# A change to a kernel

A Trainium2 kernel in Tile. Each change is traced through the code before it is run; then its result is given, and at the end why.

## The inputs

From the reference program:

~~~python
D_MODEL = 1024
BATCH = 1
SEQ = 1024
DEPTH = 1
DEC_BATCH = 8
DEC_SEQ = 8
PAST_LEN = 8192
PAGE_SIZE = 128
BRANCH_W = D_MODEL // 2
N_BRANCH = 4
HG_HEADS = 4
HG_DK = BRANCH_W // HG_HEADS
HG_DV = BRANCH_W // HG_HEADS
HG_CHUNK = 32
RW_HEAD = 64
RW_HEADS = BRANCH_W // RW_HEAD
RW_W_RANK = 64
RW_A_RANK = 64
RW_G_RANK = 128
RW_DECAY_SCALE = 0.606531
RW_GN_EPS = 64e-5
CF_WIDTH = 31
LRU_BLOCKS = 8
LRU_BW = BRANCH_W // LRU_BLOCKS
LRU_CONV = 4
LRU_C = 8.0
MLP_HIDDEN = 4 * D_MODEL
EPS = 1e-6
HG_COLS = 4 * BRANCH_W
RW_COLS = 3 * BRANCH_W + RW_W_RANK + RW_A_RANK + RW_G_RANK
CF_COLS = 2 * BRANCH_W
LRU_COLS = 2 * BRANCH_W
IN_COLS = HG_COLS + RW_COLS + CF_COLS + LRU_COLS
kernel_name = "hgrn2_rwkv7_conformer_rglru_parallel_decoder_step"
~~~

The reference program's inputs, by name, type and shape:

~~~text
x_prompt: float32 [1, 1024, 1024]
x_sample: float32 [8, 8, 1024]
state_hgrn: float32 [1, 8, 4, 128, 128]
state_rwkv: float32 [1, 8, 8, 64, 64]
state_rwkv_shift: float32 [1, 8, 1792]
state_conv: float32 [1, 8, 30, 512]
state_lru_h: float32 [1, 8, 512]
state_lru_conv: float32 [1, 8, 3, 512]
c_prompt: float32 [1, 1024]
c_sample: float32 [8, 1024]
ada_w: float32 [1, 1024, 6144]
ada_b: float32 [1, 6144]
norm_mix_g: float32 [1, 1024]
norm_mlp_g: float32 [1, 1024]
norm_final_g: float32 [1024]
w_in: float32 [1, 1024, 5888]
hg_lower: float32 [1, 512]
hg_norm_g: float32 [1, 512]
rw_mu: float32 [1, 1792]
rw_w0: float32 [1, 512]
rw_w_up: float32 [1, 64, 512]
rw_a0: float32 [1, 512]
rw_a_up: float32 [1, 64, 512]
rw_g_up: float32 [1, 128, 512]
rw_k_k: float32 [1, 512]
rw_k_a: float32 [1, 512]
rw_r_k: float32 [1, 512]
rw_ln_g: float32 [1, 512]
rw_ln_b: float32 [1, 512]
cf_dw: float32 [1, 31, 512]
cf_dw_b: float32 [1, 512]
cf_ln_g: float32 [1, 512]
cf_ln_b: float32 [1, 512]
lru_conv_w: float32 [1, 4, 512]
lru_conv_b: float32 [1, 512]
lru_wa: float32 [1, 8, 64, 64]
lru_ba: float32 [1, 512]
lru_wx: float32 [1, 8, 64, 64]
lru_bx: float32 [1, 512]
lru_lambda: float32 [1, 512]
w_branch: float32 [1, 4, 512, 1024]
w_gate: float32 [1, 1024, 4096]
b_gate: float32 [1, 4096]
w_out: float32 [1, 1024, 1024]
w_mlp1: float32 [1, 1024, 4096]
w_mlp2: float32 [1, 4096, 1024]
~~~

## The kernel

This version passes the check below. Parts that the changes do not touch are left out, as marked.

~~~python
from contextlib import ExitStack, nullcontext
import numpy as np
import concourse.bass as bass
import concourse.tile as tile
from concourse import mybir
from concourse._compat import with_exitstack
F32 = mybir.dt.float32
F32R = mybir.dt.float32r
I32 = mybir.dt.int32
U8 = mybir.dt.uint8
AF = mybir.ActivationFunctionType
OP = mybir.AluOpType
PSUM = bass.MemoryType.PSUM
DRAM = bass.MemoryType.DRAM
T = 1024
NS = 8
TS = 8
NT = T + NS * TS
# ... lines 19 to 24 stand in the diff
LN_EPS = 1e-5
_PV = [("hg_lower", 4), ("hg_norm_g", 4), ("rw_mu", 14), ("rw_w0", 4), ("rw_a0", 4), ("rw_k_k", 4), ("rw_k_a", 4),
       ("rw_r_k", 4), ("rw_ln_g", 4), ("rw_ln_b", 4), ("cf_dw", 124), ("cf_dw_b", 4), ("cf_ln_g", 4), ("cf_ln_b", 4),
       ("lru_conv_w", 16), ("lru_conv_b", 4), ("lru_ba", 4), ("lru_bx", 4), ("lru_lambda", 4), ("norm_mix_g", 8),
       ("norm_mlp_g", 8), ("norm_final_g", 8), ("b_gate", 32), ("ada_b", 48)]
PV = {}
_o = 0
for _n, _k in _PV:
    PV[_n] = _o
    _o += _k
NPV = _o
_CV = [("ident", 128), ("blk", 128), ("maskp", 128), ("masks", 128), ("bm", 8), ("sel", 16)]
# ... lines 37 to 43 left out
def _consts():
    c = np.zeros((128, NCV), np.float32)
    p = np.arange(128)
    def put(name, a):
        c[:, CV[name][0]:CV[name][0] + a.shape[1]] = a
# ... lines 49 to 58 left out
    for n, h in enumerate(HLV):
# ... lines 60 to 66 left out
def s3(a):
    return a.rearrange("p (s t) -> p s t", t=8)
class Net:
    def __init__(self, ctx, tc, A):
        self.ctx, self.tc, self.nc, self.A = ctx, tc, tc.nc, A
        self.slots = list(range(13))
    def act(self, out, in_, func=AF.Copy, bias=0.0, scale=1.0):
        return self.nc.scalar.activation(out, in_, func, bias=bias, scale=scale)
    def tt(self, out, a, b, op):
        return self.nc.vector.tensor_tensor(out, a, b, op=op)
    def stt(self, out, a, s, b, op0, op1):
        return self.nc.vector.scalar_tensor_tensor(out, a, s, b, op0=op0, op1=op1)
    def mm(self, out, lhsT, rhs, start=True, stop=True):
        return self.nc.tensor.matmul(out, lhsT, rhs, start=start, stop=stop, skip_group_check=True)
    def p(self, name, j=0):
        o = PV[name] + j
        return self.pv[:, o:o + 1]
    def c(self, name, rows=slice(0, 128)):
        a, b = CV[name]
        return self.cv[rows, a:b]
    def flat(self, name, slot):
        return self.fp.tile([128, 1120], F32, name=name, tag=f"f{self.slots[slot]}", bufs=1)
    def flat_b(self, name):
        return self.gp.tile([128, 1120], F32, name=name, tag="g")
    def base_pools(self):
# ... lines 92 to 101 stand in the diff
        nc.scalar.dma_start(self.cv, self.A["cv"])
        nc.scalar.dma_start(self.pv, self.A["pv"])
        self.ones = self.kp.tile([128, 128], F32, name="ones")
        nc.vector.memset(self.ones, 1.0)
        self.epst = self.kp.tile([128, 4], F32, name="epst")
        for i, e in enumerate((EPS, GN_EPS, LN_EPS)):
            nc.vector.memset(self.epst[:, i:i + 1], e)
        self.eps, self.gneps, self.lneps = (self.epst[:, i:i + 1] for i in range(3))
    def pmt(self, name="m"):
        return self.pm.tile([128, 512], F32, name=name, tag="m")
    def pgt(self, name="g"):
        return self.pg.tile([128, 512], F32, name=name, tag="pg")
    def weights(self, ap, prio=True):
        with self.tc.high_priority(offset=PRIO) if prio else nullcontext():
# ... lines 116 to 121 stand in the diff
    def products(self, ps, n0, n, W, X, k0, kt, nk=4):
        hi, lo = W
        xh, xl = X
        for k in range(k0, k0 + nk):
            i = k % 4
            a, b = xh(k)[:, n0:n0 + n], xl(k)[:, n0:n0 + n]
            self.mm(ps[:, :n], hi[:, i, :], a, start=k == 0, stop=False)
            self.mm(ps[:, :n], lo[:, i, :], a, start=False, stop=False)
            self.mm(ps[:, :n], hi[:, i, :], b, start=False, stop=k == kt - 1)
    def gemm(self, ap, kt, X, evac, chunks=CHUNKS):
        pss = [None] * len(chunks)
        for k0 in range(0, kt, 4):
            W = self.weights(ap[:, k0:k0 + 4, :])
            for i, (n0, n) in enumerate(chunks):
                if k0 == 0:
                    pss[i] = self.pgt("pg")
                self.products(pss[i], n0, n, W, X, k0, kt)
# ... lines 139 to 153 stand in the diff
            for (n0, n), pp in zip(CHUNKS, pss):
                for ps, W, (_, evac) in zip(pp, Ws, items):
                    self.products(ps, n0, n, W[k // 4], X, k, 8, 2)
                    if k == 6:
                        with self.tc.high_priority(offset=PRIO):
                            evac(ps, n0, n)
    def proj(self, mt, evac):
        self.gemm(self.A["w_in"][mt], KB8, self.H, evac)
    def split(self, hi, lo, src):
        self.act(hi, src)
        self.tt(lo, src, hi.bitcast(F32), OP.subtract)
    def log_table(self, after=()):
# ... lines 166 to 169 left out
    def lnp(self, out, ps, scale, eps):
        self.act(out, ps, AF.Ln, bias=eps, scale=scale)
    def exph(self, out):
        return self.act(out, out, AF.Exp, scale=-0.5)
# ... lines 174 to 176 left out
    def ada_init(self):
        nc = self.nc
        self.cs = self.kp.tile([128, KB8, 32], F32, name="cs")
        nc.scalar.dma_start(self.cs, self.A["cT"])
        self.act(self.cs, self.cs, AF.Silu)
        self.mod = self.kp.tile([128, 48, 9], F32, name="mod")
    def ada_chunk(self, n, pool, pieces):
        self.ada_sums(n, self.ada_parts(n, pool, pieces))
    def ada_parts(self, n, pool, pieces, sums=None, psum=None):
        nc = self.nc
        ps = (psum or self.pgt)("ada")
        w = KB8 // pieces
        for q in range(pieces):
            st = pool()
            nc.sync.dma_start(st, self.A["ada"][n][:, w * q:w * q + w, :])
            for i in range(w):
                k = w * q + i
                g = k % 4
                self.mm(ps[32 * g:32 * g + 32, :], self.cs[:, k, :], st[:, i, :], start=k < 4, stop=k >= 4)
        part = (sums or pool)()[:, 0, :]
        self.act(part, ps)
        return part
    def ada_sums(self, n, part, psum=None):
        p2 = (psum or self.pgt)("ada2")
        for m in range(4):
            self.mm(p2[:, m * 16:m * 16 + 16], part[:, m * 128:m * 128 + 128], self.c("sel"), start=m == 0)
        p2 = p2[:, :64].rearrange("p (a b) -> p a b", b=16)
        for m, o, w in ((0, 2 * n, 2), (2, 8 + 2 * n, 2)) if n < 4 else ((0, 4 * n, 4),):
            b = PV["ada_b"] + o
            self.tt(self.mod[:, o:o + w, :], p2[:, m:m + w, 0:9],
                    self.pv[:, b:b + w].unsqueeze(2).to_broadcast([128, w, 9]), OP.add)
    def scale_from(self, g, sc, k0=0, n=8):
        m = self.mod[:, sc * 8 + k0:sc * 8 + k0 + n, :]
        g = PV[g] + k0
        self.stt(m, m, 1.0, self.pv[:, g:g + n].unsqueeze(2).to_broadcast([128, n, 9]), OP.add, OP.mult)
    def modp(self, i, kb):
        return self.mod[:, i * 8 + kb, 0:1]
    def mods(self, i, kb):
        return self.mod[:, i * 8 + kb, 1:9].unsqueeze(2).to_broadcast([128, 8, 8])
    def sumsq(self, acc, x, tmp):
        if tmp is None:
            self.act(acc, x, AF.Square)
        else:
            self.act(tmp, x, AF.Square)
            self.tt(acc, acc, tmp, OP.add)
    def rms_finish(self, acc, out, chunks=CHUNKS):
        for n0, n in chunks:
            ps = self.pmt("rms")
            self.mm(ps[:, :n], self.ones, acc[:, n0:n0 + n])
            self.lnp(out[:, n0:n0 + n], ps[:, :n], 1.0 / D, self.eps)
            self.exph(out[:, n0:n0 + n])
    def split_mod(self, t, u, sc, sh, kb, hi, lo):
        q = s3(u)
        self.tt(q, s3(t), self.mods(sc, kb), OP.mult)
        self.tt(q, q, self.mods(sh, kb), OP.add)
        self.split(hi, lo, u)
    def rw_init(self):
        nc = self.nc
        kp = self.kp1
        self.shin = kp.tile([128, 14, 8], F32, name="shin")
        nc.scalar.dma_start(self.shin, self.A["st_shift"])
        self.shout = kp.tile([128, 14, 9], F32, name="shout")
        self.rdv = kp.tile([128, 22], F32, name="rdv")
        o, a = PV["rw_mu"], PV["rw_k_a"]
        nc.vector.tensor_scalar(self.rdv[:, 0:14], self.pv[:, o:o + 14], -1.0, 1.0, op0=OP.mult, op1=OP.add)
        nc.vector.tensor_scalar(self.rdv[:, 14:18], self.pv[:, a:a + 4], -1.0, 1.0, op0=OP.mult, op1=OP.add)
        self.rst64 = kp.tile([128, NT], U8, name="rst64")
        self.rst128 = kp.tile([128, NT], U8, name="rst128")
# ... lines 245 to 253 left out
    def rw_shift(self, *jobs, Ws=None):
        items = []
        for mt, out in jobs:
            i = mt - 16
            edge = self.rp.tile([128, 2], F32, name="edge", bufs=4)
            def evac(ps, n0, n, i=i, out=out, edge=edge):
                e = min(n, T - n0)
                mu, c = self.p("rw_mu", i), CHUNKS.index((n0, n))
                self.act(out[:, n0:n0 + n], ps[:, :n], AF.Identity, scale=self.rdv[:, i:i + 1])
                self.act(edge[:, c:c + 1] if e == n else self.shout[:, i, 0:1], ps[:, e - 1:e])
                o = out[:, n0 + 1:n0 + e]
                self.stt(o, ps[:, :e - 1], mu, o, OP.mult, OP.add)
                if c:
                    o = out[:, n0:n0 + 1]
                    self.stt(o, edge[:, c - 1:c], mu, o, OP.mult, OP.add)
                if e < n:
                    x, o = s3(ps[:, e:n]), s3(out[:, T:NT])
                    self.act(self.shout[:, i, 1:9], x[:, :, 7])
                    self.stt(o[:, :, 1:8], x[:, :, 0:7], mu, o[:, :, 1:8], OP.mult, OP.add)
                    self.stt(o[:, :, 0], self.shin[:, i, :], mu, o[:, :, 0], OP.mult, OP.add)
# ... lines 274 to 281 left out
        self.rw_shift((28, wd), (29, gd), Ws=Ws)
# ... lines 283 to 286 left out
    def small_mm(self, lhsT, rhs, evac, pool=None):
        for n0, n in CHUNKS:
# ... lines 289 to 291 left out
    def rw_block(self, j):
# ... lines 293 to 298 left out
        def pair(name, slot):
            return [self.flat(name + "0", slot)[:, :1024].rearrange("p (c a t) -> p c a t", a=2, t=64),
                    self.flat(name + "1", slot + 1)[:, :1024].rearrange("p (c a t) -> p c a t", a=2, t=64),
                    self.rp.tile([128, 1, 2, 64], F32, name=name + "s")]
        def parts(x):
            return x[:, 0:512], x[:, 512:1024], x[:, 1024:NT]
# ... lines 305 to 354 left out
        Gt.append(self.rp.tile([128, 1, 2, 128], F32, name="Gs"))
# ... lines 356 to 359 left out
        for c in range(0, 17, 4):
            w = min(4, 17 - c)
            pss = [self.pmt("G") for _ in range(2)]
# ... lines 363 to 371 left out
            g, u0, u1 = c // 4, 2 * c, 2 * c + 2 * w
# ... lines 373 to 426 left out
        py = None
        Hs = (slice(0, 64), slice(64, 128))
        Zc = lambda c, h: Gc(c)[64:128, h, 0:64]
        for c in [16] + list(range(16)):
            G = Gc(c)
# ... lines 432 to 461 left out
            else:
                pu, px = self.pmt("pus"), self.pmt("px")
# ... lines 464 to 487 left out
            if c % 8 == 0:
                py = self.py.tile([128, 512], F32, name="pyr", tag="py")
# ... lines 490 to 541 left out
    def hg_block(self, h):
# ... lines 543 to 561 left out
        acc = self.hp.tile([128, 9, 32], F32, name="hacc")
# ... lines 563 to 580 left out
        ev, od = slice(0, NT, 2), slice(1, NT, 2)
# ... lines 582 to 584 left out
        for hs in (64, 32, 16, 8, 4, 2):
# ... lines 586 to 588 left out
            X = self.flat("X", {64: 3, 32: 12, 16: 7, 8: 3, 4: 12, 2: 7}[hs])
            lo, hi = slice(0, hs), slice(hs, 2 * hs)
# ... lines 591 to 602 left out
            elif hs == 32:
# ... lines 604 to 608 left out
                for g in range(2):
                    R = slice(64 * g, 64 * g + 32)
# ... lines 611 to 613 left out
        for g in range(4):
            R = slice(32 * g, 32 * g + 32)
# ... lines 616 to 628 left out
        for sl, L in ((slice(0, 1024), 128), (slice(1024, NT), 8)):
# ... lines 630 to 637 left out
        for c0 in (0, 4, 8):
# ... lines 639 to 659 left out
            if c0 < 8:
                pss = self.pmt("hs")
# ... lines 662 to 694 left out
        sqt = self.flat("hsq", 3)
# ... lines 696 to 698 left out
        last = self.exph(rs_[:, :NT])
# ... lines 700 to 704 left out
    def cf_block(self, j):
# ... lines 706 to 710 left out
        st = self.cp.tile([128, 8, 30], F32, name="cst")
# ... lines 712 to 724 left out
        acc = self.flat_b("cacc")
        accs = acc[:, T:NT].rearrange("p (s t) -> p s t", t=8)
# ... lines 727 to 733 left out
    def cf_norm(self):
        nc = self.nc
        X = []
# ... lines 737 to 741 left out
        for n0, n in CHUNKS:
# ... lines 743 to 748 left out
            for j in range(4):
                s = self.lp.tile([128, 364], F32, name="gst", bufs=2)[:, :n]
                self.act(s, X[j][:, n0:n0 + n], AF.Square)
                self.mm(ps[:, :n], self.ones, s, start=j == 0, stop=j == 3)
            if n0 == 0:
                self.log_table()
            self.lnp(rs_[:, n0:n0 + n], ps[:, :n], 1.0 / 512, self.lneps)
        self.exph(rs_[:, :NT])
        for j in range(4):
            x = X[j][:, :NT]
            self.tt(x, x, rs_[:, :NT], OP.mult)
            self.act(x, x, AF.Silu, scale=self.p("cf_ln_g", j), bias=self.p("cf_ln_b", j))
            nc.gpsimd.dma_start(self.ysc[2][j], x)
    def lru_init(self):
        nc = self.nc
        kp = self.kp1
        self.lh = kp.tile([128, 4, 8], F32, name="lh")
        nc.scalar.dma_start(self.lh, self.A["st_lruh"])
        self.lc = kp.tile([128, 4, 8, 3], F32, name="lc")
        nc.scalar.dma_start(self.lc, self.A["st_lruc"])
        self.lho = kp.tile([128, 4, 9], F32, name="lho")
        self.lco = kp.tile([128, 4, 9, 3], F32, name="lco")
        self.lsp = kp.tile([128, 24], F32, name="lsp")
# ... lines 772 to 776 left out
        self.act(e, e, AF.Exp, scale=-1.0)
        ts(z, e, 2.0, None, op0=OP.add)
# ... lines 779 to 782 left out
        for n in range(23, 0, -2):
            self.tt(s, s, z2, OP.mult)
            ts(s, s, 1.0 / n, None, op0=OP.add)
        self.tt(s, s, z, OP.mult)
        self.stt(s, s, 2.0, m, OP.mult, OP.add)
# ... lines 788 to 791 left out
    def lru_block(self, j):
        nc = self.nc
        rp = self.flat_b("lrp")
        rs = rp[:, 3 + T:3 + T + 88].rearrange("p (s t) -> p s t", t=11)
        nc.gpsimd.memset(rp[:, 0:3], 0.0)
        nc.gpsimd.tensor_copy(rs[:, :, 0:3], self.lc[:, j])
        def ev_x(ps, n0, n):
            e = min(n, T - n0)
            self.act(rp[:, 3 + n0:3 + n0 + e], ps[:, :e])
# ... lines 801 to 808 left out
        nc.gpsimd.tensor_copy(self.lco[:, j, 0, :], rp[:, T:T + 3])
# ... lines 810 to 813 left out
        self.act(xc[:, 0:T], rp[:, 0:T], AF.Identity, scale=w(0), bias=self.p("lru_conv_b", j))
        self.act(xcs, rs[:, :, 0:8], AF.Identity, scale=w(0), bias=self.p("lru_conv_b", j))
        for i in range(1, 4):
            self.stt(xc[:, 0:T], rp[:, i:i + T], w(i), xc[:, 0:T], OP.mult, OP.add)
            self.stt(xcs, rs[:, :, i:i + 8], w(i), xcs, OP.mult, OP.add)
        rg, ig = self.flat_b("lrg"), self.flat_b("lig")
        self.small_mm(lw[:, 1, :], xc, lambda ps, n0, n: self.act(
            ig[:, n0:n0 + n], ps[:, :n], AF.Sigmoid, bias=self.p("lru_bx", j)), self.pgt)
        self.small_mm(lw[:, 0, :], xc, lambda ps, n0, n: self.act(
            rg[:, n0:n0 + n], ps[:, :n], AF.Sigmoid, bias=self.p("lru_ba", j)), self.pgt)
        self.tt(ig[:, :NT], ig[:, :NT], xc[:, :NT], OP.mult)
        th = xc
        self.act(th[:, :NT], rg[:, :NT], AF.Tanh, scale=self.sp_8[:, j:j + 1])
        e2 = self.flat_b("le2")
        self.act(e2[:, :NT], rg[:, :NT], AF.Exp, scale=self.sp_n16[:, j:j + 1])
        at = rg
        self.act(at[:, :NT], rg[:, :NT], AF.Exp, scale=self.sp_n8[:, j:j + 1])
        self.stt(e2[:, :NT], e2[:, :NT], 1.0, th[:, :NT], OP.add, OP.mult)
# ... lines 832 to 834 left out
        b0 = e2[:, T:NT].rearrange("p (s t) -> p s t", t=8)[:, :, 0]
        t8 = self.lp.tile([128, 8], F32, name="t8")
        self.tt(t8, a0, self.lh[:, j], OP.mult)
        self.tt(b0, b0, t8, OP.add)
        nc.vector.memset(a0, 0.0)
        hs = ig
        nc.vector.tensor_tensor_scan(hs[:, :NT], at[:, :NT], e2[:, :NT], 0.0, op0=OP.mult, op1=OP.add)
        nc.gpsimd.tensor_copy(self.lho[:, j, 0:1], hs[:, T - 1:T])
        nc.gpsimd.tensor_copy(self.lho[:, j, 1:9], hs[:, T:NT].rearrange("p (s t) -> p s t", t=8)[:, :, 7])
        self.tt(hs[:, :NT], hs[:, :NT], gl[:, :NT], OP.mult)
        nc.gpsimd.dma_start(self.ysc[3][j], hs[:, :NT])
# ... lines 846 to 851 stand in the diff
def trunk_kernel(ctx: ExitStack, tc: tile.TileContext, A):
    nc = tc.nc
    net = Net(ctx, tc, A)
    net.base_pools()
    net.ysc = [[net.dp.tile([128, NT], F32, name=f"y{b}_{j}") for j in range(4)] for b in range(4)]
    net.csc = [net.dp.tile([128, NT], F32, name=f"c{j}") for j in range(4)]
    with tc.high_priority(offset=3 * PRIO):
        net.ada_init()
    hctx = ExitStack()
    hpool = hctx.enter_context(tc.tile_pool(name="hpool", bufs=1, reuse_waits="tile"))
    Hh = [hpool.tile([128, NT], F32R, name=f"Hh{k}") for k in range(KB8)]
    Hl = [hpool.tile([128, NT], F32R, name=f"Hl{k}") for k in range(KB8)]
    net.H = (lambda k: Hh[k], lambda k: Hl[k])
    with tc.tile_pool(name="p0", bufs=1) as p0:
        adap = lambda: p0.tile([128, 1, 512], F32, name="adaw", tag="adaw", bufs=16)
        sums = lambda: p0.tile([128, 1, 512], F32, name="adas", tag="adas", bufs=2)
        def modulate(i, k):
            n0, n = CHUNKS[i]
            e = min(n, T - n0)
            x = X[k][:, n0:n0 + n]
            t = p0.tile([128, 364], F32, name="t", tag="t", bufs=8)[:, :n]
            hi, lo = Hh[k][:, n0:n0 + n], Hl[k][:, n0:n0 + n]
            if k % 2:
                net.act(hi[:, :e], x[:, :e], AF.Identity, scale=net.modp(1, k), bias=net.modp(0, k))
                nc.gpsimd.tensor_scalar(t[:, :e], x[:, :e], net.modp(1, k), net.modp(0, k), op0=OP.mult, op1=OP.add)
                net.tt(lo[:, :e], t[:, :e], hi[:, :e].bitcast(F32), OP.subtract)
            else:
                net.stt(t[:, :e], x[:, :e], net.modp(1, k), acc[:, n0:n0 + e], OP.mult, OP.mult)
                net.act(hi[:, :e], t[:, :e], AF.Identity, bias=net.modp(0, k))
                net.stt(lo[:, :e], t[:, :e], net.modp(0, k), hi[:, :e].bitcast(F32), OP.add, OP.subtract)
                if e < n:
                    net.tt(x[:, e:n], x[:, e:n], acc[:, T:NT], OP.mult)
            if e < n:
                net.split_mod(x[:, e:n], t[:, e:n], 1, 0, k, hi[:, e:n], lo[:, e:n])
        pyt = lambda name: net.py.tile([128, 512], F32, name=name, tag="py")
        pct = lambda name: net.pc.tile([128, 512], F32, name=name, tag="pc")
        with tc.high_priority(offset=2 * PRIO):
            X = [p0.tile([128, NT], F32, name=f"x{k}") for k in range(KB8)]
            for k in range(KB8):
                (nc.sync if k % 2 else nc.scalar).dma_start(X[k], A["xT"][k])
            acc = p0.tile([128, NT], F32, name="acc")
            net.log_table()
            for k in range(KB8):
                sq = p0.tile([128, NT], F32, name="sq", tag="sq", bufs=2)
                for n0, n in CHUNKS if k == 7 else ((0, NT),):
                    sl = slice(n0, n0 + n)
                    net.sumsq(acc[:, sl], X[k][:, sl], sq[:, sl] if k else None)
            net.rms_finish(acc, acc)
            for n0, n in CHUNKS:
                for k in range(1, KB8, 2):
                    nc.gpsimd.tensor_tensor(X[k][:, n0:n0 + n], X[k][:, n0:n0 + n], acc[:, n0:n0 + n], op=OP.mult)
            part = net.ada_parts(0, adap, 8, sums, pyt)
            Ws = [[net.weights(A["w_in"][mt][:, k0:k0 + 4, :], False) for k0 in (0, 4)] for mt in (28, 29)]
            for q in range(4):
                nxt = net.ada_parts(q + 1, adap, 8, sums, pyt) if q < 3 else None
                net.ada_sums(q, part, pct)
                net.scale_from("norm_mix_g", 1, 2 * q, 2)
                part = nxt
# ... lines 910 to 913 left out
    with ExitStack() as m:
        pool = lambda name, bufs=1: m.enter_context(tc.tile_pool(name=name, bufs=bufs, reuse_waits="tile"))
        net.kp1, net.hp, net.fp = pool("kp1"), pool("hp"), pool("fp")
        net.rp, net.cp, net.lp, net.gp = pool("rp"), pool("cp"), pool("lp"), pool("gp", NG)
# ... lines 918 to 920 left out
        net.rw_small(Ws)
        def gate_spill(b, mt):
            d = net.dp.tile([128, NT], F32, name=f"g{b}_{mt}")
            gsc[b, mt] = d
            def ev(ps, n0, n):
                t = net.lp.tile([128, 364], F32, name="gst", bufs=2)
                net.act(t[:, :n], ps[:, :n])
                nc.gpsimd.dma_start(d[:, n0:n0 + n], t[:, :n])
            net.gemm(A["w_gate"][b * 8 + mt], KB8, net.H, ev)
        spills = [(b, mt) for b in ORDER for mt in range(8)]
        adaw = lambda: net.flat_b("adaw")[:, :1024].rearrange("p (k m) -> p k m", m=512)
        fill = iter(spills)
        def filler(n):
            for _ in range(n):
                b, mt = next(fill)
                gate_spill(b, mt)
        ada = iter(range(4, 12))
        gens = {k: [f(j) for j in range(4)] for k, f in
                (("r", net.rw_block), ("h", net.hg_block), ("c", net.cf_block), ("l", net.lru_block))}
        steps = {**{k: lambda j, k=k: next(gens[k][j], None) for k in gens}, "n": lambda j: net.cf_norm(), "g": lambda j: filler(1), "a": lambda j: net.ada_chunk(next(ada), adaw, 4)}
        for j, order in enumerate(ROUNDS):
            for st in order:
                steps[st](j)
            net.slots = [net.slots[i] for i in (0, 5, 9, 2, 10, 7, 6, 4, 3, 1, 8, 11, 12)]
        assert not any(True for g in gens.values() for f in g for _ in f) and len(gsc) == len(spills) and next(ada, None) is None
# ... lines 946 to 949 left out
    hctx.close()
    mctx = ExitStack()
    merged = None
    with ExitStack() as m:
        mp = mctx.enter_context(tc.tile_pool(name="mp", bufs=1, reuse_waits="tile"))
        bp = m.enter_context(tc.tile_pool(name="bp", bufs=1, reuse_waits="tile"))
        ap, sp = (m.enter_context(tc.tile_pool(name=n, bufs=1, side="right", reuse_waits="tile")) for n in ("ap2", "sp2"))
        Mf = [mp.tile([128, NT], F32, name=f"M{k}") for k in range(KB8)]
        gates = []
        for bi, b in enumerate(ORDER):
            yh, yl = [], []
            for j in range(4):
                st = sp.tile([128, NT], F32, name="yst", tag="yst", bufs=2)
                nc.sync.dma_start(st, net.ysc[b][j])
                hi = (bp if bi % 2 else ap).tile([128, NT], F32R, name="yh", tag="yh", bufs=4)
                lo = (bp if bi % 2 else ap).tile([128, NT], F32R, name="yl", tag="yl", bufs=4)
                net.split(hi, lo, st)
                yh.append(hi)
                yl.append(lo)
            Y = (lambda k, yh=yh: yh[k], lambda k, yl=yl: yl[k])
            for mt in range(8):
                gt = mp.tile([128, NT], F32, name="gt", tag="gt", bufs=3)
                nc.sync.dma_start(gt, gsc[b, mt])
                gates.append(net.act(gt, gt, AF.Sigmoid, bias=net.p("b_gate", b * 8 + mt)))
                def ev(ps, n0, n):
                    sl = slice(n0, n0 + n)
                    if bi == 0:
                        net.tt(Mf[mt][:, sl], ps[:, :n], gt[:, sl], OP.mult)
                    else:
                        net.tt(gt[:, sl], ps[:, :n], gt[:, sl], OP.mult)
# ... lines 980 to 1076 stand in the diff
                        r, s = R[k][:, n0:n0 + n], rstd[:, n0:n0 + n]
                        if n0 + n < NT or k % 3 == 2:
                            net.act(r, r, AF.Copy, scale=net.p("norm_final_g", k))
                            nc.gpsimd.tensor_tensor(r, r, s, op=OP.mult)
# ... lines 1081 to 1086 stand in the diff
    a = {}
    x = np.concatenate([n["x_prompt"][0], n["x_sample"].reshape(64, D)], 0)
    a["xT"] = f(x.T.reshape(KB8, 128, NT))
    c = np.concatenate([n["c_prompt"], n["c_sample"]], 0)
    cp = np.zeros((128, KB8, 32), c.dtype)
    cp[:, :, :9] = c.T.reshape(KB8, 128, 9).transpose(1, 0, 2)
    a["cT"] = cp
    w = n["ada_w"][0]
    w = np.concatenate([w[:, :2048].reshape(D, 2, 4, 256).transpose(0, 2, 1, 3).reshape(D, 2048), w[:, 2048:]], 1)
    a["ada"] = f(w.reshape(KB8, 128, 12, 512).transpose(2, 1, 0, 3))
    def wt(w):
        K, M = w.shape
        return w.reshape(K // 128, 128, M // 128, 128).transpose(2, 1, 0, 3)
# ... lines 1100 to 1102 left out
    a["w_out"] = f(wt(n["w_out"][0]))
    a["w1"] = f(wt(n["w_mlp1"][0]))
    a["w2"] = f(np.stack([wt(n["w_mlp2"][0, g * 512:(g + 1) * 512]) for g in range(8)], 0))
    pv = np.zeros((128, NPV), np.float32)
    def put(name, v):
        v = v.reshape(-1, 128).T
        pv[:, PV[name]:PV[name] + v.shape[1]] = v
    for name, _ in _PV:
# ... lines 1111 to 1121 left out
    for t, name in enumerate(("lru_wa", "lru_wx")):
# ... lines 1123 to 1133 left out
_OUTS = {"y": (KB8, 128, NT), "o_hg": (4, 128, 9, 128), "o_rw": (4, 128, 9, 64), "o_shift": (128, 14, 9),
         "o_conv": (4, 128, 9, 30), "o_lruh": (128, 4, 9), "o_lruc": (128, 4, 9, 3)}
def _unpack(r):
    f = np.ascontiguousarray
    y = r["y"].reshape(D, NT).T
# ... lines 1139 to 1144 left out
    st = (hg, rw, sh, cv, lh, lc)
    return (f(y[None, :T]), f(y[T:].reshape(NS, TS, D))) + tuple(f(s[None, :1]) for s in st) + \
        tuple(f(s[None, 1:]) for s in st)
def kernel(**inputs):
# ... lines 1149 to 1153 left out
    A = {k: nc.dram_tensor(k, v.shape, mybir.dt.from_np(v.dtype), kind="ExternalInput").ap() for k, v in arrays.items()}
    for k, s in _OUTS.items():
        A[k] = nc.dram_tensor(k, s, F32, kind="ExternalOutput").ap()
# ... lines 1157 to 1160 left out
~~~

## The check

Each version is built for the chip and then run in the instruction-level simulator with its race detector on. The run must end, and the outputs must be finite and agree with the reference within bounds. A version can fail by a data race, a semaphore race, a deadlock, NaN or inf, wrong values, a read of memory that it has not written, or a refusal by the build. The simulator fills memory that was never written with NaN and refuses most reads of bytes that still belong to an earlier tile. Tile gives a tile its slot at its first write; tiles of one tag take their slots in the order in which the code first writes them, while other ready work may be reordered; a deadlock over slots is found when the kernel is built.

## Change 1, to the kernel above

~~~diff
--- before.py
+++ after.py
@@ -19,6 +19,10 @@
 D = 1024
 KB8 = D // 128
 CHUNKS = ((0, 364), (364, 362), (726, 362))
+HALF = NT // 2
+QU = HALF // 2
+HALVES = ((0, QU), (QU, QU)), ((HALF, QU), (HALF + QU, QU))
+QUARTERS = HALVES[0] + HALVES[1]
 DECAY = 0.606531
 EPS = 1e-6
 GN_EPS = 64e-5
@@ -92,10 +96,9 @@
         tc, nc, ctx = self.tc, self.nc, self.ctx
         self.kp = ctx.enter_context(tc.tile_pool(name="const", bufs=1))
         self.wp = ctx.enter_context(tc.tile_pool(name="wts", bufs=2))
-        self.pg = ctx.enter_context(tc.tile_pool(name="pg", bufs=3, space=PSUM))
-        self.pm = ctx.enter_context(tc.tile_pool(name="pm", bufs=3, space=PSUM))
-        self.pc = ctx.enter_context(tc.tile_pool(name="pc", bufs=1, space=PSUM))
-        self.py = ctx.enter_context(tc.tile_pool(name="py", bufs=1, space=PSUM))
+        self.stage = ExitStack()
+        psum = lambda name, bufs: self.stage.enter_context(tc.tile_pool(name=name, bufs=bufs, space=PSUM, reuse_waits="tile"))
+        self.py, self.pc, self.pm, self.pg = psum("py", 1), psum("pc", 1), psum("pm", 3), psum("pg", 3)
         self.dp = ctx.enter_context(tc.tile_pool(name="scr", bufs=1, space=DRAM))
         self.pv = self.kp.tile([128, NPV], F32, name="pv")
         self.cv = self.kp.tile([128, NCV], F32, name="cv")
@@ -116,6 +119,8 @@
             st = self.wp.tile([128, 4, 128], F32, name="wst", tag="wst", bufs=WST)
             hi = self.wp.tile([128, 4, 128], F32R, name="whi", tag="whi", bufs=WHI)
             lo = self.wp.tile([128, 4, 128], F32R, name="wlo", tag="wlo", bufs=WHI)
+            n = ap.shape[1]
+            st, hi, lo = st[:, :n, :], hi[:, :n, :], lo[:, :n, :]
             self.nc.sync.dma_start(st, ap)
             self.split(hi, lo, st)
         return hi, lo
@@ -139,15 +144,95 @@
                 if k0 + 4 == kt:
                     with self.tc.high_priority(offset=PRIO):
                         evac(pss[i], n0, n)
-    def gemm_cols(self, items, X):
-        Ws = [[self.weights(ap[:, k0:k0 + 4, :]) for k0 in (0, 4)] for ap, _ in items]
-        for n0, n in CHUNKS:
-            for W, (_, evac) in zip(Ws, items):
-                ps = self.pgt("pg")
-                for h in range(2):
-                    self.products(ps, n0, n, W[h], X, 4 * h, 8)
-                with self.tc.high_priority(offset=PRIO):
-                    evac(ps, n0, n)
+    def gemm_parts(self, parts, X, evac, chunks=CHUNKS):
+        pss = [None] * len(chunks)
+        xh, xl = X
+        for j, (ap, ks) in enumerate(parts):
+            hi, lo = self.weights(ap)
+            for i, (n0, n) in enumerate(chunks):
+                if j == 0:
+                    pss[i] = self.pgt("pg")
+                ps = pss[i]
+                for m, k in enumerate(ks):
+                    a, b = xh(k)[:, n0:n0 + n], xl(k)[:, n0:n0 + n]
+                    last = j == len(parts) - 1 and m == len(ks) - 1
+                    self.mm(ps[:, :n], hi[:, m, :], a, start=j == 0 and m == 0, stop=False)
+                    self.mm(ps[:, :n], lo[:, m, :], a, start=False, stop=False)
+                    self.mm(ps[:, :n], hi[:, m, :], b, start=False, stop=last)
+                if j == len(parts) - 1:
+                    with self.tc.high_priority(offset=PRIO):
+                        evac(ps, n0, n)
+    def seven_weights(self, aps):
+        with self.tc.high_priority(offset=PRIO):
+            n = iter(range(7))
+            def form(src):
+                pool = self.wp if next(n) < 4 else self.xw
+                bufs = 4 if pool is self.wp else 3
+                hi = pool.tile([128, 4, 128], F32R, name="whi", tag="whi", bufs=bufs)
+                lo = pool.tile([128, 4, 128], F32R, name="wlo", tag="wlo", bufs=bufs)
+                self.split(hi, lo, src)
+                return hi, lo
+            def block(ap, half, pool=self.wp, bufs=WST):
+                st = pool.tile([128, 4, 128], F32, name="wst", tag="wst", bufs=bufs)
+                self.nc.sync.dma_start(st, ap[:, 4 * half:4 * half + 4, :])
+                return st
+            def combined(a, b, op, out=None):
+                st = self.xw.tile([128, 4, 128], F32, name="wcm", tag="wcm", bufs=1) if out is None else out
+                self.tt(st, a, b, op)
+                return st
+            a11 = block(aps[0], 0)
+            W = {1: form(a11)}
+            a12 = block(aps[0], 1)
+            W[2] = form(a12)
+            a21 = block(aps[1], 0)
+            s3 = combined(a11, a21, OP.subtract)
+            a22 = block(aps[1], 1, self.xw, 1)
+            s1 = combined(a21, a22, OP.add, a21)
+            W[5] = form(s1)
+            s2 = combined(s1, a11, OP.subtract, a11)
+            W[6] = form(s2)
+            W[7] = form(s3)
+            W[4] = form(a22)
+            W[3] = form(combined(a12, s2, OP.subtract, a12))
+        return W
+    def product(self, ps, W, X, cs, start=True):
+        hi, lo = W
+        xh, xl = X
+        for c in cs:
+            for i in range(4):
+                self.mm(ps[:, c, :QU], hi[:, i, :], xh[c][i], start=start and i == 0, stop=False)
+                self.mm(ps[:, c, :QU], lo[:, i, :], xh[c][i], start=False, stop=False)
+                self.mm(ps[:, c, :QU], hi[:, i, :], xl[c][i], start=False, stop=i == 3)
+    def pqt(self, name):
+        return self.pq.tile([128, 2, 512], F32, name=name, tag="pq")
+    def seven(self, W, F, evac, cs):
+        pick = lambda t: t[:, cs[0]:cs[-1] + 1, :QU]
+        prio = lambda: self.tc.high_priority(offset=PRIO)
+        pa, pb = self.pqt("pa"), self.pqt("pb")
+        def kept():
+            with prio():
+                u = self.ev.tile([128, 2, QU], F32, name="u", tag="u", bufs=4)
+                self.act(pick(u), pick(pa))
+            return u
+        self.product(pa, W[1], F["B11"], cs)
+        u1 = kept()
+        self.product(pb, W[2], F["B21"], cs)
+        with prio():
+            evac(0, 0, pb, u1, pick)
+        pe, pc = self.pqt("pe"), self.pqt("pc")
+        self.product(pe, W[5], F["T1"], cs)
+        self.product(pa, W[6], F["T2"], cs, start=False)
+        u2 = kept()
+        self.product(pa, W[7], F["T3"], cs, start=False)
+        u3 = kept()
+        with prio():
+            evac(1, 1, pe, u3, pick)
+        self.product(pc, W[4], F["T4"], cs)
+        with prio():
+            evac(1, 0, pc, u3, pick)
+        self.product(pe, W[3], F["B22"], cs, start=False)
+        with prio():
+            evac(0, 1, pe, u2, pick)
     def gemm_first(self, items, Ws, X):
         pss = [[f("pg") for f in (self.pgt, self.pmt)] for _ in CHUNKS]
         for k in range(0, 8, 2):
@@ -846,6 +931,7 @@
 PRIO = 3000
 WST, WHI = 3, 4
 NG = 5
+NA = 9
 ROUNDS = ('rraggrggchcagllgghghh', 'rragrggchgcagllgghghh', 'rragrggchgcagllgghghh', 'rragrggchcgagllhgnghgh')
 ORDER = (3, 1, 2, 0)
 @with_exitstack
@@ -980,97 +1066,175 @@
                         net.tt(Mf[mt][:, sl], Mf[mt][:, sl], gt[:, sl], OP.add)
                 net.gemm(A["w_br"][b * 8 + mt], 4, Y, ev)
     net.log_table(gates)
-    rp = ctx.enter_context(tc.tile_pool(name="resid", bufs=1, side="right", reuse_waits="tile"))
-    R = [rp.tile([128, NT], F32, name=f"R{k}") for k in range(KB8)]
-    accs = rp.tile([128, NT], F32, name="accs")
-    def add_resid(ps, n0, n, mt, gi):
+    right = lambda st, name: st.enter_context(tc.tile_pool(name=name, bufs=1, side="right", reuse_waits="tile"))
+    left = lambda st, name: st.enter_context(tc.tile_pool(name=name, bufs=1, reuse_waits="tile"))
+    last, ractx = ExitStack(), ExitStack()
+    pools = right(last, "resb"), right(ractx, "resa")
+    RR = [[p.tile([128, KB8, HALF], F32, name="rh", tag="rh")] + [p.tile([128, HALF], F32, name=n) for n in ("accs", "rstd2")]
+          for p in reversed(pools)]
+    xsp = net.dp.tile([2, 128, KB8, HALF], F32, name="xsp")
+    def add_resid(r, n0, ps, n, mt, gi, fresh=False):
         e = min(n, T - n0)
-        r = R[mt]
-        net.stt(r[:, n0:n0 + e], ps[:, :e], net.modp(gi, mt), r[:, n0:n0 + e], OP.mult, OP.add)
+        if fresh:
+            net.act(r[:, :e], ps[:, :e], scale=net.modp(gi, mt))
+        else:
+            net.stt(r[:, :e], ps[:, :e], net.modp(gi, mt), r[:, :e], OP.mult, OP.add)
         if e < n:
-            t = net.kp.tile([128, 8, 8], F32, name="t64", tag="t64", bufs=2)
+            t = s3(r[:, e:n]) if fresh else net.kp.tile([128, 8, 8], F32, name="t64", tag="t64", bufs=2)
             net.tt(t, ps[:, e:n].rearrange("p (s t) -> p s t", t=8), net.mods(gi, mt), OP.mult)
-            net.tt(r[:, T:NT], r[:, T:NT], t.rearrange("p s t -> p (s t)"), OP.add)
-    def add_sq(n0, n, mt):
-        t = rp.tile([128, 364], F32, name="sqt", tag="sqt", bufs=2)[:, :n] if mt else None
-        net.sumsq(accs[:, n0:n0 + n], R[mt][:, n0:n0 + n], t)
+            if not fresh:
+                net.tt(r[:, e:n], r[:, e:n], t.rearrange("p s t -> p (s t)"), OP.add)
+    def add_sq(acc, r, mt, pool):
+        t = pool.tile([128, 364], F32, name="sqt", tag="sqt", bufs=2)[:, :r.shape[-1]] if mt else None
+        net.sumsq(acc, r, t)
+    def norm_terms(c, ps):
+        R, accs, rstd = RR[c]
+        for q in range(2):
+            sl = slice(q * QU, q * QU + QU)
+            net.mm(ps[q], net.ones, accs[:, sl])
+            net.lnp(rstd[:, sl], ps[q], 1.0 / D, net.eps)
+            net.exph(rstd[:, sl])
+    fctx = ExitStack()
+    def column_forms(c):
+        R, accs, rstd = RR[c]
+        e = T - HALF if c else HALF
+        def normed(k):
+            r = R[:, k, :]
+            net.stt(r[:, :e], r[:, :e], net.modp(4, k), rstd[:, :e], OP.mult, OP.mult)
+            net.act(r[:, :e], r[:, :e], AF.Identity, bias=net.modp(3, k))
+        def split_form(f, i, src):
+            net.split(F[f][0][c][i], F[f][1][c][i], src)
+        if c:
+            q = R[:, :, e:]
+            net.tt(q, q, rstd[:, e:].unsqueeze(1).to_broadcast([128, KB8, HALF - e]), OP.mult)
+            for j, op in ((4, OP.mult), (3, OP.add)):
+                m = net.mod[:, 8 * j:8 * j + 8, 1:9].unsqueeze(3).to_broadcast([128, KB8, 8, 8])
+                x = q.rearrange("p k (s t) -> p k s t", t=8)
+                net.tt(x, x, m, op)
+        part = lambda k, h: R[:, k, h * QU:h * QU + QU]
+        for f, o in (("B11", 0), ("B21", 4)):
+            for i in range(4):
+                normed(i + o)
+                split_form(f, i, part(i + o, 0))
+        for f, out, a, b in (("T1", (0, 0), (0, 1), (0, 0)), ("T2", (0, 0), (4, 1), (0, 0)),
+                             ("T3", (0, 1), (4, 1), (0, 1)), ("T4", (4, 0), (4, 0), (0, 0))):
+            for i in range(4):
+                net.tt(part(i + out[0], out[1]), part(i + a[0], a[1]), part(i + b[0], b[1]), OP.subtract)
+                split_form(f, i, part(i + out[0], out[1]))
+        for i in range(4):
+            split_form("B22", i, part(i + 4, 1))
     with ExitStack() as m:
-        op_ = m.enter_context(tc.tile_pool(name="op", bufs=1, reuse_waits="tile"))
-        Mh = [op_.tile([128, NT], F32R, name=f"Mh{k}") for k in range(KB8)]
-        Ml = [op_.tile([128, NT], F32R, name=f"Ml{k}") for k in range(KB8)]
-        for n0, n in CHUNKS:
+        op_ = left(m, "op")
+        M = [[[op_.tile([128, HALF], F32R, name=f"M{p}{k}") for k in range(KB8)] for p in "hl"] for _ in range(2)]
+        for half in range(2):
             for k in range(KB8):
-                sl = slice(n0, n0 + n)
-                net.split(Mh[k][:, sl], Ml[k][:, sl], Mf[k][:, sl])
-        for k in range(KB8):
-            nc.sync.dma_start(R[k], A["xT"][k])
-        for mt in range(8):
+                net.split(M[half][0][k], M[half][1][k], Mf[k][:, half * HALF:half * HALF + HALF])
+        for half in range(2):
+            for k in range(KB8):
+                nc.sync.dma_start(RR[half][0][:, k, :], A["xT"][k][:, half * HALF:half * HALF + HALF])
+        for half in range(2):
+            R, accs, rstd = RR[half]
+            for mt in range(8):
+                def ev(ps, n0, n):
+                    r = R[:, mt, n0:n0 + n]
+                    add_resid(r, half * HALF + n0, ps, n, mt, 2)
+                    add_sq(accs[:, n0:n0 + n], r, mt, op_)
+                net.gemm(A["w_out"][mt], KB8, (lambda k: M[half][0][k], lambda k: M[half][1][k]), ev, HALVES[0])
+                nc.gpsimd.dma_start(xsp[half][:, mt, :], R[:, mt, :])
+            if half == 0:
+                norm_terms(0, [net.pmt("rms")[:, :QU] for _ in range(2)])
+    mctx.close()
+    fpool = left(fctx, "forms")
+    F = {f: [[None] * 2 for _ in "hl"] for f in ("B11", "B21", "T1", "T2", "T3", "T4", "B22")}
+    for c in range(2):
+        for f in F:
+            for p in range(2):
+                F[f][p][c] = [fpool.tile([128, QU], F32R, name=f"{f}{'hl'[p]}{c}{i}") for i in range(4)]
+    net.xw = left(fctx, "xw")
+    column_forms(0)
+    net.stage.close()
+    with tc.tile_pool(name="pq", bufs=4, space=PSUM, reuse_waits="tile") as net.pq:
+        with tc.high_priority(offset=2 * PRIO):
+            ps = net.pqt("rms")
+            norm_terms(1, [ps[:, q, :QU] for q in range(2)])
+            column_forms(1)
+        ractx.close()
+        asc = [net.dp.tile([32, 128, NT], F32R, name=f"a{p}") for p in "hl"]
+        with ExitStack() as m:
+            net.ev = right(m, "ev")
+            half2 = lambda name, dt: net.ev.tile([128, 2, QU], dt, name=name, tag=name, bufs=2)
+            def evac(j):
+                def f(row, half, ps, u, pick):
+                    x, hi, lo = half2("x", F32), half2("ah", F32R), half2("al", F32R)
+                    px = pick(x)
+                    net.tt(px, pick(ps), pick(u), OP.add)
+                    net.act(px, px, AF.Relu)
+                    net.act(px, px, AF.Square)
+                    net.split(pick(hi), pick(lo), px)
+                    for d, t in zip(asc, (hi, lo)):
+                        d = d[2 * j + row].rearrange("p (c h n) -> p c h n", h=2, n=QU)[:, :, half, :]
+                        nc.gpsimd.dma_start(pick(d), pick(t))
+                return f
+            for j in range(16):
+                W = net.seven_weights((A["w1"][2 * j], A["w1"][2 * j + 1]))
+                for cs in ((0,), (1,)) if j == 0 else ((0, 1),):
+                    net.seven(W, F, evac(j), cs)
+                if j == 8:
+                    KK = pools[0].tile([128, 8, HALF], F32R, name="KK", tag="rh")
+                    for p in range(2):
+                        for i in range(2):
+                            for h in range(2):
+                                nc.sync.dma_start(KK[:, 4 * p + 2 * i + h, :].bitcast(F32),
+                                                  asc[p][i][:, h * HALF:h * HALF + HALF].bitcast(F32))
+    fctx.close()
+    with ExitStack() as m:
+        rp = right(last, "resid")
+        psum = lambda name, bufs: m.enter_context(tc.tile_pool(name=name, bufs=bufs, space=PSUM, reuse_waits="tile"))
+        net.pg, net.pm = psum("pg2", 5), psum("pm2", 3)
+        R = [rp.tile([128, NT], F32, name=f"R{k}") for k in range(KB8)]
+        accs = rp.tile([128, NT], F32, name="accs")
+        rstd = rp.tile([128, NT], F32, name="rstd3")
+        ap_ = left(m, "ap")
+        GROUPS = ((0, 1), (2, 3, 4, 5, 6, 7), tuple(range(8, 16)), tuple(range(16, 24)), (24, 25, 26, 27), (28, 29, 30, 31))
+        def parts(ks, mt):
+            out = []
+            for g in sorted({k // 4 for k in ks}):
+                own = [k for k in ks if k // 4 == g]
+                out.append((A["w2"][g, mt][:, own[0] % 4:own[-1] % 4 + 1, :], own))
+            return out
+        class Kept:
+            def __init__(self, i):
+                self.i = i
+            def __getitem__(self, key):
+                h = key[1].start // HALF
+                return KK[:, self.i + h, key[1].start - h * HALF:key[1].stop - h * HALF]
+        for gi, ks in enumerate(GROUPS):
+            Xs = {}
+            for k in ks:
+                if gi == 0:
+                    Xs[k] = Kept(2 * k), Kept(4 + 2 * k)
+                else:
+                    t = [ap_.tile([128, NT], F32R, name=f"a{p}", tag=f"a{p}", bufs=NA) for p in "hl"]
+                    for x, d in zip(t, asc):
+                        nc.sync.dma_start(x.bitcast(F32), d[k].bitcast(F32))
+                    Xs[k] = t
+            Y = (lambda k: Xs[k][0], lambda k: Xs[k][1])
             def ev(ps, n0, n):
-                add_resid(ps, n0, n, mt, 2)
-                add_sq(n0, n, mt)
-            net.gemm(A["w_out"][mt], KB8, (lambda k: Mh[k], lambda k: Ml[k]), ev)
-    mctx.close()
-    h2p = ctx.enter_context(tc.tile_pool(name="h2", bufs=1, reuse_waits="tile"))
-    Gh = [h2p.tile([128, NT], F32R, name=f"Gh{k}") for k in range(KB8)]
-    Gl = [h2p.tile([128, NT], F32R, name=f"Gl{k}") for k in range(KB8)]
-    with ExitStack() as m:
-        op_ = m.enter_context(tc.tile_pool(name="op2", bufs=1, side="right", reuse_waits="tile"))
-        rstd = op_.tile([128, NT], F32, name="rstd2")
-        net.rms_finish(accs, rstd)
-        for n0, n in CHUNKS:
-            e = min(n, T - n0)
-            for k in range(KB8):
-                u = op_.tile([128, 364], F32, name="u", tag="u", bufs=6)[:, :n]
-                r, hi, lo = R[k][:, n0:n0 + n], Gh[k][:, n0:n0 + n], Gl[k][:, n0:n0 + n]
-                if k % 2:
-                    nc.gpsimd.tensor_tensor(u[:, :e], r[:, :e], rstd[:, n0:n0 + e], op=OP.mult)
-                    net.act(hi[:, :e], u[:, :e], AF.Identity, scale=net.modp(4, k), bias=net.modp(3, k))
-                    nc.gpsimd.tensor_scalar(u[:, :e], u[:, :e], net.modp(4, k), net.modp(3, k), op0=OP.mult, op1=OP.add)
-                    net.tt(lo[:, :e], u[:, :e], hi[:, :e].bitcast(F32), OP.subtract)
-                else:
-                    net.stt(u[:, :e], r[:, :e], net.modp(4, k), rstd[:, n0:n0 + e], OP.mult, OP.mult)
-                    net.act(hi[:, :e], u[:, :e], AF.Identity, bias=net.modp(3, k))
-                    net.stt(lo[:, :e], u[:, :e], net.modp(3, k), hi[:, :e].bitcast(F32), OP.add, OP.subtract)
-                if e < n:
-                    net.tt(u[:, e:n], r[:, e:n], rstd[:, T:NT], OP.mult)
-                    net.split_mod(u[:, e:n], u[:, e:n], 4, 3, k, hi[:, e:n], lo[:, e:n])
-    with ExitStack() as m:
-        ap_ = m.enter_context(tc.tile_pool(name="ap", bufs=1, reuse_waits="tile"))
-        X2 = (lambda k: Gh[k], lambda k: Gl[k])
-        for g in range(8):
-            ah, al = [], []
-            def first(i):
-                hi = ap_.tile([128, NT], F32R, name="ah", tag="ah", bufs=5)
-                lo = ap_.tile([128, NT], F32R, name="al", tag="al", bufs=5)
-                ah.append(hi)
-                al.append(lo)
-                def ev(ps, n0, n):
-                    sl = slice(n0, n0 + n)
-                    r = ap_.tile([128, 364], F32, name="rl", tag="rl", bufs=3)
-                    net.act(r[:, :n], ps[:, :n], AF.Relu)
-                    net.act(hi[:, sl], r[:, :n], AF.Square)
-                    net.tt(r[:, :n], r[:, :n], r[:, :n], OP.mult)
-                    net.tt(lo[:, sl], r[:, :n], hi[:, sl].bitcast(F32), OP.subtract)
-                return A["w1"][g * 4 + i], ev
-            i0 = 0
-            if g == 0:
-                net.gemm_cols([first(i) for i in range(2)], X2)
-                i0 = 2
-            for i in range(i0, 4):
-                w, ev = first(i)
-                net.gemm(w, KB8, X2, ev)
-            Y = (lambda k, ah=ah: ah[k], lambda k, al=al: al[k])
-            if g < 7:
+                add_resid(R[mt][:, n0:n0 + n], n0, ps, n, mt, 5, gi == 0)
+                if gi == len(GROUPS) - 1:
+                    add_sq(accs[:, n0:n0 + n], R[mt][:, n0:n0 + n], mt, ap_)
+            if gi < len(GROUPS) - 1:
                 for mt in range(8):
-                    net.gemm(A["w2"][g, mt], 4, Y, lambda ps, n0, n: add_resid(ps, n0, n, mt, 5))
+                    net.gemm_parts(parts(ks, mt), Y, ev, QUARTERS if gi == 0 else CHUNKS)
+                    if gi == 1:
+                        x = ap_.tile([128, NT], F32, name="xr", tag="xr", bufs=1)
+                        for h in range(2):
+                            nc.sync.dma_start(x[:, h * HALF:h * HALF + HALF], xsp[h][:, mt, :])
+                        net.tt(R[mt], R[mt], x, OP.add)
                 continue
-            rstd = ap_.tile([128, NT], F32, name="rstd3")
             for cs in (CHUNKS[:2], CHUNKS[2:]):
                 for mt in range(8):
-                    def ev(ps, n0, n):
-                        add_resid(ps, n0, n, mt, 5)
-                        add_sq(n0, n, mt)
-                    net.gemm(A["w2"][g, mt], 4, Y, ev, cs)
+                    net.gemm_parts(parts(ks, mt), Y, ev, cs)
                 net.rms_finish(accs, rstd, cs)
                 for n0, n in cs:
                     for k in range(KB8):
@@ -1081,6 +1245,7 @@
                         else:
                             net.stt(r, r, net.p("norm_final_g", k), s, OP.mult, OP.mult)
                         (nc.sync if k % 2 else nc.scalar).dma_start(A["y"][k][:, n0:n0 + n], r)
+    last.close()
 def _pack(i):
     n = {k: np.asarray(v) for k, v in i.items()}
     f = np.ascontiguousarray
~~~

### Trace

1. Hunks in order.
 - Constants: HALF=544, QU=272, HALVES and QUARTERS.
 - `base_pools`: the PSUM pools move to `self.stage`: py 1 + pc 1 + pm 3 + pg 3 = 8 banks.
 - `weights`: slices its tiles to `ap.shape[1]` blocks.
 - `gemm_cols` goes. `gemm_parts`, `seven_weights`, `product`, `pqt` and `seven` come (tags wst, whi, wlo, wcm, pq, u).
 - `NA = 9`.
 - Tail of `trunk_kernel`: residual in halves (resa, resb), DRAM `xsp` and `asc`, pools op, forms, xw, pq, ev, resid, ap, pg2, pm2, and tile KK.

2. Is the seven-product algebra right? The forms are S3=A11-A21, S1=A21+A22, S2=S1-A11 and W[3]=A12-S2. On the other side, T1 writes part(i,0)=B12-B11, T2 writes part(i,0)=B22-T1, T3 writes part(i,1)=B22-B12, and T4 writes part(i+4,0)=B21-T2. In `seven`, pa holds P1 (u1), then P1+P6 (u2), then +P7 (u3).
 - C11 = pb+u1 = P1+P2.
 - C22 = pe+u3 = U3+P5.
 - C21 = pc+u3, where A22(B21-T2) carries the minus sign of the usual form.
 - C12 = pe+u2 after P3 is added = U2+P5+P3.
All four match Winograd's scheme. The evac indices (0,0), (1,1), (1,0), (0,1) are row, then column half, which agrees.

3. Are in-place sources overwritten too early? `s2 = combined(s1, a11, OP.subtract, a11)` overwrites a11 after W[1] and s3 have read it. s1 overwrites a21 after s3. `combined(a12, s2, ...)` reads s2 in a11, still held. T3 overwrites B12 after T1. T4 overwrites B21 after its split. B22 is never overwritten. Closed by the code order, which Tile's dependencies keep.

4. Do the PSUM flags hold? `pqt` is [128,2,512] fp32, so c picks one bank and `ps[:, c, :QU]` is 1088 bytes of it. The first product starts with i==0 in each bank; later ones use start=False, and nothing else issues a start there. The Trainium skill's PSUM page says `last_mm` has no observable effect and a write without `first_mm` adds where the bit is set. ScalarE reads between products do not alter bits. So pa and pe accumulate. The write after `kept()` is a WAR on one tile, which Tile orders.

5. PSUM slots: pq 4×2 = 8 banks after `net.stage.close()`. "rms" takes slot 0, then pa 1, pb 2, pe 3, and pc takes 0 once rms is read. The second call's pa needs one slot that the first call frees, such as pb's slot 2, free once evac(0, 0) has read it. No cycle. Later pg2 5 + pm2 3 = 8, and QUARTERS needs four pg tiles of five.

6. Weight slots: in wp, whi has 4 (W1, W2, W5, W6); in xw, 3 (W7, W4, W3); wst has 3 in wp (a11, a12, a21) and 1 in xw (a22). The next j's a11 waits for a21's slot, released after `W[5] = form(s1)` and s2, which wait at most for older W slots released by older products. PE runs P1, P2, P5, P6, P7, P4, P3. Nothing older waits on a newer one.

7. `M` names repeat: `name=f"M{p}{k}"` is built for both halves with bufs=1. Distinct names get distinct slots elsewhere, so equal names may share one. Would that deadlock? Half 1's splits, earlier in code, would wait for half 0's eight gemms. Those need M[0], weights, PSUM and RR[0], none of which depends on M[1]; `Mf` simply stays alive in mp. Blocked splits can be passed by other ready work. So there is a delay at worst, not a cycle.

8. Column bounds. c=1: e = 1024-544 = 480, so q is 64 columns, read before `normed` writes [:480]. `add_resid` for start 816: e=208, remainder 64; for 726: e=298, remainder 64; for 0: e=n. When fresh, both column ranges are written before any add, and gi=0 covers all 1088 columns by QUARTERS. The `xr` addition restores the residual from xsp once per mt at gi=1.

9. xsp is stored by a gpsimd DMA before `normed` overwrites R; the in-place write waits on that DMA as a tracked WAR. accs and rstd2 are written by mt=0 and `norm_terms` before any reader.

10. asc: the view (c h n) = 2·2·272 = 1088, and `pick(d)` has the shape of `pick(t)`. j=0 runs cs (0,) and then (1,), writing only the columns it reads in u, x, hi and lo. Rows 2j+row cover 0 to 31. KK index 4p+2i+h matches Kept(2k) and Kept(4+2k) plus h; j=0 wrote rows 0 and 1. KK shares tag rh (17408 bytes) with RR[1]'s tile, whose last read is `column_forms(1)`.

11. DMA dtypes: the stores of F32R run on gpsimd, where the Trainium skill's DMA page puts a float32r destination, because it counts as a cast. The loads on sync bitcast both sides to F32, so no cast is needed. Whether the builder wants the matmul's F32R input marked by its producer is not stated; the bytes were already rounded by ScalarE and VectorE.

12. `gemm_parts`: group (2..7) gives w2[0][:, 2:4] and w2[1][:, 0:4], matching m over ks. First start is j=0,m=0; last stop is on the final block. `ah` and `al` have NA=9 slots against at most 8 live, so the next group's loads wait for releases only.

13. Operand rules: evac has one PSUM input. The sample-column multiply has free dims 8·8·8, three dims, which the three-pattern layout carries. Copy with an AP scale already occurs at the final norm.

14. Space, at its tightest: forms 112×1088=121856; xw 8×2048=16384; wp 11×2048=22528; resa + resb 2×(17408+2176+2176)=43520. Sum 204288. Const as printed: pv 1312, cv 536×4=2144, ones 512, epst 32, cs 1024, mod 1728, t64 512 = 7264. Total 211552 of the about 208 KiB the SBUF page leaves usable. Margin about 1,200. ev is 8704+13056=21760, exactly resa's room. Unprinted lines could add small const tiles; no printed line breaks the limit. The op stage is below this even with both M halves apart.

15. Pool stacks: left forms, xw close after op and mp; right resa closes above resb, ev opens and closes there, then resid, and `last.close()` unwinds resid and resb. LIFO holds.

16. Weighing: no fault found. The riskiest new access is KK's reuse of the rh slot and its read of asc, closed by the tag's release after `column_forms(1)` and by row indices 0 and 1 written at j=0. Residual risks are the margin of about 1,200 bytes and a builder check on F32R loads. The forecast is a pass.

Verdict before the run: it passes the check (chance of passing: 76 in 100).

### Result

The version passed the check. It also gave the right result on a Trainium2 chip.

## Why change 1 passed

A near version deadlocked:

~~~text
DeadlockException: Deadlock detected!
Tile wst_17516 (needed by I-17517, InstDMACopy from kernel.py::177) is waiting for a slot of tag 'wst' (without tag= or offset=, a tile's tag is its name) of pool 'wts' (bufs=3); all of that tag's slots are held by wst_17500, wst_17506, wst_17512.
If the tiles on a line above must be live at the same time, raise bufs= for their tag or give some of them another tag.
  line 1322, in kernel: with _tile.TileContext(nc, schedule_with_timeline_sim=True) as tc:
~~~

From that version to this one:

~~~diff
--- before.py
+++ after.py
@@ -173,10 +173,10 @@
                 self.split(hi, lo, src)
                 return hi, lo
-            def block(ap, half):
-                st = self.wp.tile([128, 4, 128], F32, name="wst", tag="wst", bufs=WST)
+            def block(ap, half, pool=self.wp, bufs=WST):
+                st = pool.tile([128, 4, 128], F32, name="wst", tag="wst", bufs=bufs)
                 self.nc.sync.dma_start(st, ap[:, 4 * half:4 * half + 4, :])
                 return st
             def combined(a, b, op, out=None):
-                st = self.xw.tile([128, 4, 128], F32, name="wcm", tag="wcm", bufs=2) if out is None else out
+                st = self.xw.tile([128, 4, 128], F32, name="wcm", tag="wcm", bufs=1) if out is None else out
                 self.tt(st, a, b, op)
                 return st
@@ -187,5 +187,5 @@
             a21 = block(aps[1], 0)
             s3 = combined(a11, a21, OP.subtract)
-            a22 = block(aps[1], 1)
+            a22 = block(aps[1], 1, self.xw, 1)
             s1 = combined(a21, a22, OP.add, a21)
             W[5] = form(s1)
~~~

The easiest place to break was the `wst` tag in `seven_weights`. Tag `wst` of pool `wts` has `WST` = 3 slots. One call keeps three of them for long: a11, a12 and a21 are not only split but reused in place, as s2, as the operand of W[3], and as s1. a21's slot is released only after `s1 = combined(a21, a22, OP.add, a21)` and the forms and sums that read s1, and that line needs a22.

In the near version a22 was a fourth `wst` tile of the same pool. It waited for a slot of a11, a12 or a21. a11 waits for s2, which needs s1; a12 waits for s2; a21 waits for s1; and s1 needs a22. That closes the cycle. The message says exactly this: `wst_17516`, needed by a DMA, waits while three `wst` tiles of `bufs=3` hold all slots. By the diff's hunk header, `kernel.py::177` is the `dma_start` line of `block`, so the waiting tile is one that `block` loads. The ids, 6, 6 and 4 apart, fit a11, a12, a21 and a22 of one call: after a11 and after a12 come a DMA and a `form`, and after a21 a DMA and the `wcm` sum.

`a22 = block(aps[1], 1, self.xw, 1)` moves a22 to a slot in another pool, so three slots serve three tiles. The rule, that a tile waits for a release when all its tag's slots are held, comes from the message.

The trace in hindsight. Step 6 decided it: "wst has 3 in wp (a11, a12, a21) and 1 in xw (a22)" is the count that matters, though step 6 never says that the three are held until a22 arrives.

Step 14's terms recount: cv's 536 columns are 4×128+8+16, the printed const tiles come to 7264 bytes, and 211552 and a margin of about 1,200 follow. But `NCV` and other `kp` tiles may depend on left-out lines, so the step rests partly on them, as it says. Step 11 rests on an unstated builder rule. The pass settles both doubts, and step 7's.

To carry over. When staging tiles are combined in place, count per tag how many must be live before the first can be released, and compare that with `bufs`.
